# A change to a kernel

A Trainium2 kernel in raw Bass. Each change is traced through the code before it is run; then its result is given, and at the end why.

## The inputs

From the reference program:

~~~python
D_MODEL = 1024
BATCH = 1
SEQ = 1024
DEPTH = 1
CHUNK = 64
HEAD_DIM = 64
A_Q_HEADS = 8
A_KV_HEADS = 2
A_GROUP = A_Q_HEADS // A_KV_HEADS
WINDOW = 128
WIN_CHUNKS = WINDOW // CHUNK
KEY_SPAN = WIN_CHUNKS * CHUNK
B_HEADS = 4
B_V_DIM = 2 * HEAD_DIM
Q_BLOCK = 128
D_FF = 4 * D_MODEL
PLE_DIM = 256
NUM_BUCKETS = 32
MAX_DISTANCE = 128
N_BIAS_HEADS = A_Q_HEADS + B_HEADS
A_Q_W = A_Q_HEADS * HEAD_DIM
A_KV_W = A_KV_HEADS * HEAD_DIM
B_QK_W = B_HEADS * 2 * HEAD_DIM
B_V_W = B_HEADS * B_V_DIM
IN_W = A_Q_W + 2 * A_KV_W + 2 * B_QK_W + B_V_W
MIX_W = A_Q_W + B_V_W
EPS = 1e-6
kernel_name = "hybrid_swa_sink_diffattn_block"
_drawn_inputs = setup_inputs
def setup_inputs(seed: int = 0) -> dict:
    key = jax.random.key(seed)
    ks = jax.random.split(key, 20)
    f32 = jnp.float32
    nrm = lambda k, shape, s: jax.random.normal(k, shape, f32) * s
    gain = lambda k, shape: 1.0 + 0.05 * jax.random.normal(k, shape, f32)
    return {
        "x": nrm(ks[0], (BATCH, SEQ, D_MODEL), 1.0),
        "p": nrm(ks[1], (DEPTH, BATCH, SEQ, PLE_DIM), 1.0),
        "attn_norm_g": gain(ks[2], (DEPTH, D_MODEL)),
        "w_in": nrm(ks[3], (DEPTH, D_MODEL, IN_W), D_MODEL ** -0.5),
        "rel_bias": nrm(ks[4], (NUM_BUCKETS, N_BIAS_HEADS), 0.5),
        "sinks": nrm(ks[5], (DEPTH, A_Q_HEADS), 1.0),
        "lam_q1": nrm(ks[6], (DEPTH, HEAD_DIM), 0.1),
        "lam_k1": nrm(ks[7], (DEPTH, HEAD_DIM), 0.1),
        "lam_q2": nrm(ks[8], (DEPTH, HEAD_DIM), 0.1),
        "lam_k2": nrm(ks[9], (DEPTH, HEAD_DIM), 0.1),
        "subln_g": gain(ks[10], (DEPTH, B_V_DIM)),
        "w_out": nrm(ks[11], (DEPTH, MIX_W, D_MODEL), MIX_W ** -0.5),
        "mlp_norm_g": gain(ks[12], (DEPTH, D_MODEL)),
        "w_up": nrm(ks[13], (DEPTH, D_MODEL, D_FF), D_MODEL ** -0.5),
        "w_down": nrm(ks[14], (DEPTH, D_FF, D_MODEL), D_FF ** -0.5),
        "ple_norm_g": gain(ks[15], (DEPTH, D_MODEL)),
        "w_ple_gate": nrm(ks[16], (DEPTH, D_MODEL, D_MODEL), D_MODEL ** -0.5),
        "w_ple_proj": nrm(ks[17], (DEPTH, PLE_DIM, D_MODEL), PLE_DIM ** -0.5),
        "final_norm_g": gain(ks[18], (D_MODEL,)),
    }
def setup_inputs(seed=0):
    import zlib
    import numpy as np
    out = dict(_drawn_inputs(seed))
    spreads = {}
    factors = {'sinks': 8.0, 'lam_q1': 104.816, 'lam_k2': 101.248, 'ple_norm_g': 23.09, 'lam_k1': 2.943}
    for name, (base, spread) in spreads.items():
        noise = np.random.default_rng([zlib.crc32(name.encode()), seed]).standard_normal(out[name].shape)
        drawn = base * np.exp(spread * noise) if base else spread * noise
        out[name] = __import__('jax').numpy.asarray(drawn.astype(out[name].dtype))
    for name, factor in factors.items():
        out[name] = (out[name] * factor).astype(out[name].dtype)
    return out
~~~

## The kernel

This version passes the check below. Parts that the changes do not touch are left out, as marked.

~~~python
from contextlib import ExitStack
import numpy as np
import concourse.bass as bass
from concourse import mybir
ALU = mybir.AluOpType
ACT = mybir.ActivationFunctionType
F32 = mybir.dt.float32
F32R = mybir.dt.float32r
AX_X = mybir.AxisListType.X
P = 128
T = 1024
D = 1024
DT = D // P
TT = T // P
HALF = T // 2
HD = 64
A_HEADS, B_HEADS = 8, 4
CHUNKS = 8
# ... lines 19 to 28 left out
VA_BLOCK = {0: 13, 1: 19}
OUT0 = 24
# ... lines 31 to 43 stand in the diff
def k_block(h):
    return 1 if h == 0 else 3 * h + 1
# ... lines 46 to 95 left out
def build(nc, x, p, attn_norm_g, w_in, rel_bias, sinks, lam_q1, lam_k1, lam_q2, lam_k2, subln_g, w_out,
          mlp_norm_g, w_up, w_down, ple_norm_g, w_gate, w_ple, final_norm_g, onehot, out):
    ctx = ExitStack()
    with ctx:
# ... lines 100 to 104 left out
        def at(name, shape, dtype, offset):
            return nc.alloc_sbuf_tensor_at(name, shape, dtype, offset=offset)
        def sem(name):
            return ctx.enter_context(nc.semaphore(name))
        KB_ = 1024
        a_u = area(64 * KB_)
        a_h = area(36 * KB_)
        a_z = area(68 * KB_)
# ... lines 113 to 119 left out
        z_lo = at("z_lo", [P, DT * T], F32R, a_u)
        block_lo = [at(f"block_lo{n}", [P, T], F32R, a_u + (32 + 4 * n) * KB_) for n in range(8)]
# ... lines 122 to 146 left out
        q_hi = [at(f"q_hi{hh}", [P, T], F32R, a_z + o * KB_) for hh, o in enumerate((64, 20, 12, 64))]
        z_hi = at("z_hi", [P, DT * T], F32R, a_z)
        up_hi = at("up_hi", [P, 7 * 2 * T], F32R, a_z)
        block_hi = [at(f"block_hi{n}", [P, T], F32R, a_z + (56 + 4 * n) * KB_) for n in range(3)]
        t4_lo = at("t4_lo", [P, 2 * T], F32R, a_z + 56 * KB_)
        first_a12 = at("first_a12", [P, D], F32, a_z + 64 * KB_)
# ... lines 153 to 158 stand in the diff
        y_out = at("y_out", [P, TT * D], F32, a_z)
        w_raw = at("w_raw", [P, 2 * D], F32, a_ring)
        raw_x = [at("raw_x0", [P, D], F32, a_acc), at("raw_x1", [P, D], F32, a_sq)]
        w_hi = at("w_hi", [P, 2 * D], F32R, a_ring + 8 * KB_)
        w_lo = at("w_lo", [P, 2 * D], F32R, a_ring + 16 * KB_)
        rstd = at("rstd", [P, T], F32, a_rstd)
        diag = at("diag", [P, TT * P], F32, a_rstd)
        acc_mlp = at("acc_mlp", [P, T], F32, a_rstd)
        acc = at("acc", [P, T], F32, a_acc)
# ... lines 168 to 170 left out
        sqt = at("sqt", [P, T], F32, a_sq)
# ... lines 172 to 175 left out
        g_col = small("g_col", 33)
# ... lines 177 to 193 left out
        def bank(b, n=1):
            return ps[:, 512 * b:512 * (b + n)]
# ... lines 196 to 202 stand in the diff
            return (ORDER[k] + 1) * P
        def s_at(k, t):
# ... lines 205 to 219 left out
        raw_full = [sem("raw_full0"), sem("raw_full1")]
        hi_done, lo_done = sem("hi_done"), sem("lo_done")
        blk_done = sem("blk_done")
        ps_free = sem("ps_free")
# ... lines 224 to 259 left out
        act_hi, act_ok = sem("act_hi"), sem("act_ok")
        sq_t, sq_ok = sem("sq_t"), sem("sq_ok")
        z_pos, z_sq = sem("z_pos"), sem("z_sq")
        t_ok, s_dve, s_pool = sem("t_ok"), sem("s_dve"), sem("s_pool")
        op_hi, op_lo = sem("op_hi"), sem("op_lo")
        p_done, dn_free = sem("p_done"), sem("dn_free")
# ... lines 266 to 275 left out
        ple_done, gt_r, gt_s, gt_m = sem("ple_done"), sem("gt_r"), sem("gt_s"), sem("gt_m")
        h_gain = sem("h_gain")
        y_tr, y_act, y_dve = sem("y_tr"), sem("y_act"), sem("y_dve")
        half_mm, h_last, sq_last = sem("half_mm"), sem("h_last"), sem("sq_last")
# ... lines 280 to 282 left out
        def half_of(r):
            return slice(r * HALF, (r + 1) * HALF)
# ... lines 285 to 308 left out
        def up_product(c, n):
            return stage_block(2 * c, n)
        def product(c, n):
            return stage_block(2 * c + 1, n)
# ... lines 313 to 326 left out
        def down_bank(c, n, i):
            a, b, third, d = pairs_of(c)
            pair = ((a, d), (third, b))[n % 2][i // 2]
            return bank(2 * pair + i % 2)
        RAW = {B11: 0, T3: 1, B22: 2, B21: 3, T1: 4, T2: 5, T4: 6}
        B12_RAW, B11_LO = 1, 7
# ... lines 333 to 339 stand in the diff
        wup_v, wdown_v, wple_v = kview(w_up), kview(w_down), kview(w_ple)
        wout_a = w_out.rearrange("(k p) n -> p k n", p=HD)
        @block.sync
        def _(sp):
            def raw(s):
                return w_raw[:, s * D:(s + 1) * D].rearrange("p (k m) -> p k m", m=P)
            def load(b, s, src, wait=True):
                if wait:
                    sp.wait_ge(lo_done, b - 1)
                for k in range(0, DT, 4):
                    sp.dma_start(raw(s)[:, k:k + 4, :], src[:, k:k + 4, :]).then_inc(raw_full[s], 16)
            def load_in(b, col, wait=True):
                load(b, b % 2, win_v[:, :, col:col + P], wait)
            def load_v(hh):
                load_in(v_block(hh), 1792 + hh * P, wait=hh > 0)
            def load_k(hh):
                load_in(k_block(hh), 1280 + hh * P, wait=hh > 0)
# ... lines 357 to 452 left out
            def load_lo(c, i):
                m = stream(c, i)
                sp.dma_start(up_lo[:, m % 2 * 2 * T:(m % 2 + 1) * 2 * T].bitcast(F32), lo_save[i]).then_inc(lo_in[m % 2], 16)
# ... lines 456 to 466 left out
            sp.wait_ge(lo_done, OUT1 + 7)
            load_a11(0)
            sp.wait_ge(lo_done, OUT1 + 8)
# ... lines 470 to 476 left out
            for c in range(CHUNKS):
                g = 2 * c
                if c:
                    sp.wait_ge(blk_done, up_product(c, 0) + 1 - DONE0)
# ... lines 481 to 488 stand in the diff
                    load_lo(c, 3)
                else:
                    sp.wait_ge(b22_lo, 4)
                    save_lo(3, up_lo[:, 2 * T:4 * T])
                sp.wait_ge(lo_done, up_product(c, 3) + 1)
                if c == 0:
                    sp.wait_ge(sq_ok, 2 * DT + 1)
                load_a22(g + 1)
                sp.wait_ge(lo_done, up_product(c, 4) + 1)
                load_a21(g + 1)
                sp.wait_ge(blk_done, up_product(c, 3) + 1 - DONE0)
                if c == 0:
                    sp.wait_ge(lo_saved[2], 16)
                    sp.wait_ge(lo_saved[4], 16)
# ... lines 503 to 508 stand in the diff
                        sp.wait_ge(lo_saved[n], 16)
                load_lo(c + 1, 0)
                sp.wait_ge(blk_done, up_product(c, 6) + 1 - DONE0)
                load_lo(c + 1, 1)
                sp.wait_ge(s_pool, 2 * g + 4)
                sp.wait_ge(s_dve, 2 * g + 4)
                load_a11(g + 2)
                sp.wait_ge(lo_done, product(c, 4) + 1)
                load_a21(g + 2)
                sp.wait_ge(lo_done, product(c, 5) + 1)
# ... lines 519 to 540 stand in the diff
            sp.wait_ge(blk_done, GATE0 - DONE0)
            sp.dma_start(p_raw[:, :].rearrange("q (t m) -> q t m", m=PLE),
# ... lines 543 to 550 left out
            for t in range(TT - 1):
# ... lines 552 to 555 left out
                sp.dma_start(out[0, t * P:(t + 1) * P, :], y_out[:, t * D:(t + 1) * D]).then_inc(y_out_sp, 16)
            sp.wait_ge(y_out_sp, 16 * (TT - 1))
        @block.gpsimd
        def _(pool):
# ... lines 560 to 662 left out
            slot = [w_raw[:, 0:D], w_raw[:, D:2 * D]]
            def raw_lo(b, raw):
                s = b % 2
                pool.wait_ge(hi_done, b + 1)
                nc.gpsimd.tensor_tensor(w_lo[:, s * D:(s + 1) * D], raw, w_hi[:, s * D:(s + 1) * D].bitcast(F32),
                                        ALU.subtract).then_inc(lo_done, 1)
            def sum_s2(g):
                pool.wait_ge(s_dve, 2 * g + 1)
                pool.wait_ge(lo_done, stage_block(g, 0) + 1)
                nc.gpsimd.tensor_tensor(slot[0], s_sum[:, :], slot[0], ALU.subtract).then_inc(s_pool, 1)
            def sum_s4(g):
                x = 1 - a22_slot(g)
                pool.wait_ge(raw_x_full[x], 32 * (g + 1))
                pool.wait_ge(lo_done, stage_block(g, 2) + 1)
                a12 = raw_x[x] if g else first_a12
                nc.gpsimd.tensor_tensor(s_sum[:, :], a12[:, :], slot[0], ALU.subtract).then_inc(s_pool, 1)
            add_square(DT - 1)
            for j in range(DT):
                if j < DT - 2:
                    split_lo(OUT1 + j + 2, j % 2)
                elif j == DT - 2:
                    raw_lo(MLP0, slot[0])
                if j == DT - 1:
# ... lines 686 to 700 stand in the diff
                if c:
                    raw_lo(up_product(c, 0), slot[0])
                    sum_s2(g)
                    raw_lo(up_product(c, 1), s_sum[:, :])
                raw_lo(up_product(c, 2), slot[0])
# ... lines 706 to 708 left out
                else:
                    raw_lo(up_product(c, 3), a12[:, :])
# ... lines 711 to 713 left out
                raw_lo(up_product(c, 4), slot[1])
# ... lines 715 to 721 stand in the diff
                sum_s2(g)
                raw_lo(product(c, 1), s_sum[:, :])
                raw_lo(product(c, 2), slot[0])
                sum_s4(g)
# ... lines 726 to 745 stand in the diff
                pool.wait_ge(pw_hi, j + 1)
                w = slice(2 * s * P, (2 * s + 2) * P)
                nc.gpsimd.tensor_tensor(ple_lo[:, 2 * T + 2 * s * P:2 * T + (2 * s + 2) * P], pw_raw[:, w],
                                        ple_hi[:, 2 * T + 2 * s * P:2 * T + (2 * s + 2) * P].bitcast(F32),
                                        ALU.subtract).then_inc(pw_lo, 1)
# ... lines 751 to 763 left out
        def _(act):
# ... lines 765 to 768 left out
            slot = [w_raw[:, 0:D], w_raw[:, D:2 * D]]
# ... lines 770 to 948 left out
            def slot_hi(b, s, n):
                act.wait_ge(raw_full[s], raw_count(n))
                raw_hi(b, slot[s])
# ... lines 952 to 963 left out
            for n, j in enumerate(OUT_ORDER):
# ... lines 965 to 973 left out
                if n % 2 == 0:
# ... lines 975 to 977 left out
                    nc.scalar.activation(b12_bank(j), h[:, j * T + HALF:(j + 1) * T], ACT.Copy,
                                         scale=g_col[:, 8 + j:9 + j]).then_inc(b12_ok, 1)
# ... lines 980 to 995 left out
            def round_block(dst, raw, ready, n):
                act.wait_ge(ready, n)
                nc.scalar.copy(dst[:, :], raw).then_inc(op_hi, 1)
            def square_hidden(c, m, raw, to):
                act.wait_ge(z_pos, 4 * c + m + 1)
                nc.scalar.activation(to, raw[:, :], ACT.Square).then_inc(z_sq, 1)
            def round_down(c, n, ready, count):
                if n >= 3:
                    act.wait_ge(blk_done, product(c, n - 3) + 1 - DONE0)
                _, _, third, d = pairs_of(c)
# ... lines 1006 to 1010 left out
            def copy_first(c):
                a, b, _, _ = pairs_of(c)
                act.wait_ge(blk_done, up_product(c, 0) + 1 - DONE0)
                if c:
                    act.wait_ge(dn_free, 32 * (c - 1) + 30)
                    nc.scalar.copy(bank(2 * b, 2), bank(2 * a, 2)).then_inc(up_copied, 1)
                else:
                    nc.scalar.copy(bank(2 * a, 2), bank(2 * b, 2)).then_inc(up_copied, 1)
            def copy_third(c):
# ... lines 1020 to 1025 stand in the diff
                last = c == CHUNKS - 1
                if c:
                    sum_hi(up_product(c, 1), s_sum[:, :], s_dve, 2 * g + 1)
                copy_first(c)
                if c:
                    sum_hi(up_product(c, 2), slot[0], s_pool, 2 * g + 1)
# ... lines 1032 to 1036 left out
                sum_hi(up_product(c, 5), s_sum[:, :], s_pool, 2 * g + 2)
                square_hidden(c, 0, r11, r11[:, :])
                if c == 0:
                    act.wait_ge(lo_saved[4], 16)
# ... lines 1041 to 1048 stand in the diff
                _, _, _, d = pairs_of(c)
                square_hidden(c, 2, r12, bank(2 * d, 2))
                round_down(c, 1, t_ok, 4 * c + 2)
                sum_hi(product(c, 1), s_sum[:, :], s_dve, 2 * g + 1)
                round_down(c, 2, t_ok, 4 * c + 3)
                square_hidden(c, 3, r21, r21[:, :])
                sum_hi(product(c, 2), slot[0], s_pool, 2 * g + 1)
                round_down(c, 3, z_sq, 4 * c + 2)
                sum_hi(product(c, 3), s_sum[:, :], s_pool, 2 * g + 2)
                round_down(c, 4, t_ok, 4 * c + 3)
                sum_hi(product(c, 4), slot[1], s_dve, 2 * g + 2)
# ... lines 1060 to 1092 stand in the diff
                act.wait_ge(pw_full[s], 8 * (j - s + 2))
                nc.scalar.copy(ple_hi[:, 2 * T + 2 * s * P:2 * T + (2 * s + 2) * P],
                               pw_raw[:, 2 * s * P:(2 * s + 2) * P]).then_inc(pw_hi, 1)
            for s in range(2):
                split_pw_hi(s, s, wait=False)
            act.wait_ge(ple_tr, 1)
            nc.scalar.copy(ple_hi[:, 0:T], bank(4, 2)).then_inc(ple_hi_ok, 1)
            take_rstd(3, 6)
            act.wait_ge(ple_tr, 2)
            nc.scalar.copy(ple_hi[:, T:2 * T], bank(6, 2)).then_inc(ple_hi_ok, 1)
            def sigmoid(n, s):
                act.wait_ge(gt_r, n + 1)
# ... lines 1105 to 1116 stand in the diff
                        final_gain(2 * i + s - 2)
            sigmoid(DT - 2, 0)
            for j in range(DT - 4, DT - 1):
                final_gain(j)
            for r in range(2):
                act.wait_ge(gt_r, DT + r)
                tj = temp[1][:, half_of(r)]
                nc.scalar.activation(tj, tj, ACT.Sigmoid).then_inc(gt_s, 1)
                act.wait_ge(h_last, r + 1)
                nc.scalar.activation(temp[0][:, half_of(r)],
                                     h[:, (DT - 1) * T + r * HALF:(DT - 1) * T + (r + 1) * HALF], ACT.Copy,
                                     scale=g_col[:, 24 + DT - 1:24 + DT]).then_inc(h_gain, 1)
            for t in Y_ACT:
                act.wait_ge(pow_ok, 4 + t // 4)
                act.wait_ge(y_tr, t + 1)
                nc.scalar.activation(y_out[:, t * D:(t + 1) * D], y_banks(t), ACT.Copy,
                                     scale=rs8[:, t:t + 1]).then_inc(y_act, 1)
# ... lines 1134 to 1137 left out
        def _(pe):
# ... lines 1139 to 1145 left out
            def wblock(b, pair, xh, xl, ready=None, base_=0, hooks=None):
                s = b % 2
                pe.wait_ge(lo_done, b + 1)
                for k in range(DT):
                    if hooks and k in hooks:
                        hooks[k]()
                    if ready is not None:
                        pe.wait_ge(ready, base_ + k + 1)
                    w0 = s * D + k * P
                    mm = passes(w_hi[:, w0:w0 + P], w_lo[:, w0:w0 + P], xh, xl, k, pair, k == 0, k == DT - 1)
                mm.then_inc(blk_done, 1)
            def half_step(bank_, s, half, k, xh, xl, first, last):
                w0 = s * D + k * P
                wh, wl = w_hi[:, w0:w0 + P], w_lo[:, w0:w0 + P]
                x0 = slice(k * T + half * HALF, k * T + (half + 1) * HALF)
                if xh is None:
                    xh, xl, x0 = u_hi[half], u_lo[half], slice(k * HALF, (k + 1) * HALF)
                for n, (w, xx) in enumerate(((wh, xh), (wh, xl), (wl, xh))):
                    mm = nc.tensor.matmul(bank(bank_), w, xx[:, x0], start=(first and n == 0), stop=(last and n == 2))
                return mm
            def half_block(s, half, ks, xh=None, xl=None, pair=None):
                pair = 2 * s if pair is None else pair
                for k in ks:
                    mm = half_step(pair + half, s, half, k, xh, xl, k == 0, k == DT - 1)
                return mm
# ... lines 1171 to 1237 left out
            def score_b(u):
# ... lines 1239 to 1245 left out
                for c in range(0, n, HALF):
                    w = min(HALF, n - c)
                    for m, (qq, kk) in enumerate(((qh, kh), (ql, kh), (qh, kl))):
                        for t in range(2):
                            rows, s0 = slice(t * HD, (t + 1) * HD), s_at(k, t) + c
# ... lines 1251 to 1281 left out
            def score_a(v):
# ... lines 1283 to 1297 left out
                for jj in range(2):
                    for g in range(2):
                        rows, c = slice(g * HD, (g + 1) * HD), s_a(v) + g * HALF + jj * 256
# ... lines 1301 to 1365 left out
            def part_a(q):
# ... lines 1367 to 1376 left out
                for n in o_share(q - 12):
                    j, step = o_step(n)
# ... lines 1379 to 1409 left out
            def sums(n, bank_, squares, missing=0):
                pe.wait_ge(sq_ok, (DT + 1) * n + DT - missing)
                for t in range(TT):
                    o = bank_ * 512 + t
                    mm = nc.tensor.matmul(ps[:, o:o + 1], squares[:, t * P:(t + 1) * P], ones[:, 0:1], start=True,
                                          stop=True)
                mm.then_inc(stat, 1)
            def step(o, w0, s, xh, xl, first, last, onto=False):
                wh, wl = w_hi[:, s * D + w0:s * D + w0 + P], w_lo[:, s * D + w0:s * D + w0 + P]
                for m, (w, xx) in enumerate(((wh, xh), (wh, xl), (wl, xh))):
                    mm = nc.tensor.matmul(o, w, xx, start=(first and m == 0), stop=(last and m == 2),
                                          skip_group_check=onto)
                return mm
# ... lines 1423 to 1460 left out
            def products(c, n):
                b = product(c, n)
                x = (B11, T1, T2, B22, T3, T4, B21)[n]
                xh, xl = block_hi[n % 3], block_lo[RAW[x] if n else B11_LO]
                pe.wait_ge(lo_done, b + 1)
                pe.wait_ge(op_lo, 7 * c + n + 1)
                for i in range(4):
                    if n < 2 and i in (0, 2):
                        if (n, i) == (0, 2):
                            pe.wait_ge(op_lo, 7 * c + 2)
                        elif (n, i) == (1, 0):
                            pe.wait_ge(t_ok, 4 * c + 4)
                        else:
                            pe.wait_ge(z_pos, 4 * c + (1, 4)[n])
                    elif n in (2, 3, 4, 5):
                        pe.wait_ge(dn_free, 32 * c + 4 * (n - 2) + i + 1)
                    elif n == 6:
                        pe.wait_ge(dn_free, 32 * c + 16 + 2 * i + 2)
                    for kk in range(2):
# ... lines 1480 to 1495 stand in the diff
                        pe.wait_ge(t_lo, 16)
                        sums(1, 5, acc_mlp)
                    if (c, n) == (0, 3):
                        up_products(c, n, range(1))
                        spread(2, 4)
# ... lines 1501 to 1531 stand in the diff
                mm.then_inc(ple_done, 1)
            def turn_ple(k):
# ... lines 1534 to 1537 left out
                mm.then_inc(ple_tr, 1)
            def turn_second():
# ... lines 1540 to 1550 stand in the diff
            pe.wait_ge(ple_lo_ok, 2)
            ple(0, 0, free=False)
            ple(1, 1, free=False)
            for j in range(2, DT - 2):
                gate_block(j)
                ple(j, j % 2)
# ... lines 1557 to 1563 stand in the diff
                    mm = nc.tensor.transpose(ps[:, o + j * P:o + (j + 1) * P], src, ident[:, :])
                return mm
# ... lines 1566 to 1576 stand in the diff
                    mm = nc.tensor.matmul(ps[:, 6 * 512 + TT + t:6 * 512 + TT + t + 1], sqt[:, t * P:(t + 1) * P],
                                          ones[:, 0:1], start=True, stop=True)
# ... lines 1579 to 1583 left out
            pe.wait_ge(gt_r, DT + 1)
# ... lines 1585 to 1595 left out
        def _(dve):
# ... lines 1597 to 1717 left out
            def lo_a(v):
                j0 = 2 * (v % 2)
                hi, lo = u_tokens(u_hi, v // 2, j0, j0 + 2), u_tokens(u_lo, v // 2, j0, j0 + 2)
# ... lines 1721 to 1723 left out
            def take_out(j, half):
                b = JOB_BANK[f"O{j}", half]
                hj = h[:, j * T + half * HALF:j * T + (half + 1) * HALF]
# ... lines 1727 to 1822 left out
            for hh in range(B_HEADS):
                for k in range(TT):
                    if (hh, k) == (3, 7):
                        dve.wait_ge(bias_ok, 3)
# ... lines 1827 to 1845 stand in the diff
                diagonals(n)
                dve.wait_ge(rstd_ok, n)
            def gained_rest(x, i, j, half, out_at, hi_ok, n, out_ok):
                o = up_hi_at(x) + i * HALF
                dve.wait_ge(hi_ok, n)
                nc.vector.scalar_tensor_tensor(out=up_lo[:, out_at:out_at + HALF],
                                               in0=h[:, j * T + half * HALF:j * T + (half + 1) * HALF],
                                               scalar=g_col[:, 8 + j:9 + j], in1=up_hi[:, o:o + HALF].bitcast(F32),
                                               op0=ALU.mult, op1=ALU.subtract).then_inc(out_ok, 1)
            def token_sum(i, n):
                x = T_ORDER[n]
                out = bank(T_BANK[x])
                g0, g4 = g_col[:, 8 + i:9 + i], g_col[:, 12 + i:13 + i]
# ... lines 1859 to 1883 left out
            def sum_s1(g):
                x = a22_slot(g)
                dve.wait_ge(raw_full[1], raw_count(g))
                dve.wait_ge(raw_x_full[x], 32 * (g + 1))
                if g:
                    dve.wait_ge(lo_done, stage_block(g - 1, 5 if g % 2 else 3) + 1)
                nc.vector.tensor_tensor(s_sum[:, :], w_raw[:, D:2 * D], raw_x[x][:, :], ALU.add).then_inc(s_dve, 1)
# ... lines 1891 to 1895 left out
            def first_s2():
                dve.wait_ge(s_dve, 1)
                dve.wait_ge(lo_done, MLP0 + 1)
                nc.vector.tensor_tensor(w_raw[:, 0:D], s_sum[:, :], w_raw[:, 0:D], ALU.subtract).then_inc(s_pool, 1)
# ... lines 1900 to 1903 left out
            for n, j in enumerate(OUT_ORDER):
# ... lines 1905 to 1913 left out
                else:
                    for m in range(1, 4):
# ... lines 1916 to 1927 stand in the diff
                for i in range(4):
                    gained_rest(B21, i, i + 4, 0, i * HALF, b21_hi, i + 1, b21_lo)
                dve.wait_ge(stat, 1)
                mean_square(2, ps[:, 5 * 512:5 * 512 + TT])
                dve.wait_ge(blk_done, up_product(0, 1) + 1 - DONE0)
# ... lines 1933 to 1935 left out
            def plus_third(c, to, n):
                a, b, third, d = pairs_of(c)
                dve.wait_ge(blk_done, up_product(c, n) + 1 - DONE0)
                dve.wait_ge(up_third, c + 1)
                if c:
                    dve.wait_ge(dn_free, 32 * c)
                nc.vector.tensor_tensor(bank(2 * to, 2), bank(2 * b, 2), block_raw[RAW[T4]][:, :], ALU.subtract
                                        ).then_inc(up_sum, 1)
            def hidden(c, m, pair, half, raw):
                z = bank(2 * pair, 2).rearrange("p (i t) -> p i t", t=HALF)
                to = raw[:, :].rearrange("p (i t) -> p i t", t=HALF)
                r = rstd[:, half_of(half)].unsqueeze(1).to_broadcast([P, 2, HALF])
                nc.vector.scalar_tensor_tensor(out=to, in0=z, scalar=0.0, in1=r, op0=ALU.max,
                                               op1=ALU.mult).then_inc(z_pos, 1)
            def rest(count, lo, raw, hi):
                dve.wait_ge(op_hi, count)
                nc.vector.tensor_tensor(block_lo[lo][:, :], raw, hi[:, :].bitcast(F32), ALU.subtract).then_inc(op_lo, 1)
            def rest_of(c, n):
                _, _, third, d = pairs_of(c)
# ... lines 1955 to 1959 left out
            def gather(c, n):
                d0 = 32 * c + 4 * n if n < 5 else 32 * c + 4 * n + 4
                for i in range(4):
# ... lines 1963 to 1982 left out
                    for hq in to:
                        nc.vector.tensor_tensor(hq, o, hq, ALU.add).then_inc(dn_free, 1)
            for c in range(CHUNKS):
                a, b, third, d = pairs_of(c)
                g = 2 * c
                last = c == CHUNKS - 1
# ... lines 1989 to 1992 left out
                    dve.wait_ge(rstd_ok, 2)
# ... lines 1994 to 2019 stand in the diff
                block_sum(third2, r22[:, :], d2)
                dve.wait_ge(t_ok, 4 * c + 2)
                block_sum(block_raw[RAW[T3]][:, :], third2, r11[:, :])
                rest_of(c, 1)
                dve.wait_ge(blk_done, up_product(c, 6) + 1 - DONE0)
                hidden(c, 3, b, 0, r21)
                rest_of(c, 2)
                dve.wait_ge(z_sq, 4 * c + 4)
# ... lines 2028 to 2035 left out
                rest_of(c, 5)
# ... lines 2037 to 2048 stand in the diff
                nc.vector.tensor_tensor(ple_lo[:, k * T:(k + 1) * T], bank(4 + 2 * k, 2),
                                        ple_hi[:, k * T:(k + 1) * T].bitcast(F32), ALU.subtract).then_inc(ple_lo_ok, 1)
            def gate(j, s):
# ... lines 2052 to 2058 stand in the diff
                dve.wait_ge(gt_m, j + 1)
                nc.vector.tensor_tensor(hj, hj, tj, ALU.add).then_inc(ps_free, 1)
            for j in range(DT - 2):
                gate(j, j % 2)
            gate(DT - 2, 0)
# ... lines 2064 to 2070 stand in the diff
                hj = h[:, (DT - 1) * T + r * HALF:(DT - 1) * T + (r + 1) * HALF]
                dve.wait_ge(gt_s, DT + r)
                dve.wait_ge(ple_done, DT)
# ... lines 2074 to 2080 stand in the diff
                c = slice(4 * r, 4 * r + 4)
                dve.wait_ge(stat, 4 + r)
                nc.vector.scalar_tensor_tensor(out=mean[:, c], in0=ps[:, 6 * 512 + TT + 4 * r:6 * 512 + TT + 4 * r + 4],
                                               scalar=1.0 / D, in1=mean_b[:, c], op0=ALU.mult,
                                               op1=ALU.add).then_inc(mean_ok, 1)
            def scaled_out(t):
                dve.wait_ge(pow_ok, 4 + t // 4)
                dve.wait_ge(y_tr, t + 1)
                nc.vector.tensor_scalar(y_out[:, t * D:(t + 1) * D], y_banks(t), rs8[:, t:t + 1], None,
                                        ALU.mult).then_inc(y_dve, 1)
# ... lines 2091 to 2093 left out
            nc.vector.tensor_scalar(mean_b[:, :], ps[:, 6 * 512:6 * 512 + TT], 1.0 / D, EPS, ALU.mult,
                                    ALU.add).then_inc(part_ok, 1)
# ... lines 2096 to 2123 left out
~~~

## The check

Each version is built for the chip and then run in the instruction-level simulator with its race detector on. The run must end, and the outputs must be finite and agree with the reference within bounds. A version can fail by a data race, a semaphore race, a deadlock, NaN or inf, wrong values, a read of memory that it has not written, or a refusal by the build. The simulator fills memory that was never written with NaN and refuses most reads of bytes that still belong to an earlier tile. The race detector takes semaphore waits and drains, with what follows from them, as order. Queue order serves between TensorE's matmuls and transposes, except in the row-tile case below; on another engine it does not order a compute instruction's write after an earlier compute instruction's read, whatever the distance. It also counts as data races, when nothing orders them, two engines on one PSUM bank and 32-partition quadrant, reads included; two matmuls from different row tiles of one tiling mode into one bank and quadrant; and two Pool instructions in which different Q7 cores both read or both write the same 16 partitions, the cores being counted from each operand's start partition. A wait on an engine's compute instruction covers its earlier compute instructions. Most reads of SBUF or PSUM bytes last written under another tensor's name are refused, padding included.

## Change 1, to the kernel above

~~~diff
--- before.py
+++ after.py
@@ -31,13 +31,16 @@
 OUT1 = OUT0 + DT
 MLP0 = OUT1 + DT
 LAST_STAGE = 2 * CHUNKS - 1
-GATE0 = MLP0 + 7 * LAST_STAGE + 4
+GATE0 = MLP0 + 14 * CHUNKS
 DONE0 = MLP0 - 2
 ORDER = (0, 7, 1, 6, 2, 5, 3, 4)
 B11, T1, T2, B22, T3, T4, B21 = range(7)
 UP = (B11, T1, T2, B21, T3, B22, T4)
 STREAMED = (B11, T1, B21, B22, T4)
 OUT_ORDER = (0, 4, 1, 5, 2, 6, 3, 7)
+DN0 = 32 * (CHUNKS - 1)
+PIECES = [(e, 1, DN0 + 13 + e) for e in range(4)] + [(4 + i, 1, DN0 + 18 + 2 * i) for i in range(4)]
+PIECES += [(4 + i, 0, DN0 + 25 + i) for i in range(4)] + [(e, 0, DN0 + 29 + e) for e in range(4)]
 Y_DVE, Y_ACT = (2, 4, 6), (0, 1, 3, 5, 7)
 def v_block(h):
     return 0 if h == 0 else 3 * h
@@ -153,6 +156,8 @@
         s_sum = at("s_sum", [P, D], F32, a_h + 32 * KB_)
         ple_hi = at("ple_hi", [P, 2 * T + 4 * P], F32R, a_z + 32 * KB_)
         ple_lo = at("ple_lo", [P, 2 * T + 4 * P], F32R, a_z + 42 * KB_)
+        acc_g = at("acc_g", [P, T], F32, a_z + 42 * KB_)
+        sq_g = at("sq_g", [P, T], F32, a_z + 46 * KB_)
         p_raw = at("p_raw", [P, TT * PLE], F32, a_z + 52 * KB_)
         pw_raw = at("pw_raw", [P, 4 * P], F32, a_z + 60 * KB_)
         temp = [at("temp0", [P, T], F32, a_z + 64 * KB_), at("temp1", [P, T], F32, a_h + 32 * KB_)]
@@ -196,7 +201,7 @@
         def b12_bank(i):
             return bank((2, 3, 2, 5)[i])
         def y_banks(t):
-            return bank((0, 4, 2)[t % 3], 2)
+            return bank((2, 4, 0)[t % 3], 2)
         def x_banks(t):
             return bank((4, 6, 0, 2, 4, 6, 4, 6)[t], 2)
         def keys_b(k):
@@ -333,7 +338,6 @@
         T_BANK = {T1: 0, T3: 1, T2: 4, T4: 5}
         T_ORDER = (T1, T3, T2, T4)
         r11, r12, r22, r21 = (block_raw[n] for n in (RAW[B11], B12_RAW, RAW[B22], RAW[B21]))
-        LAST = 7 * (CHUNKS - 1)
         def kview(w):
             return w.rearrange("(k p) n -> p k n", p=P)
         win_v, wout_v, wgate_v = kview(w_in), kview(w_out), kview(w_gate)
@@ -481,8 +485,6 @@
                     load_lo(c, 2)
                 sp.wait_ge(s_pool, 2 * g + 2)
                 sp.wait_ge(s_dve, 2 * g + 2)
-                if c == CHUNKS - 1:
-                    break
                 load_a11(g + 1)
                 if c:
                     sp.wait_ge(blk_done, up_product(c, 1) + 1 - DONE0)
@@ -503,6 +505,8 @@
                 load_lo(c, 4)
                 sp.wait_ge(lo_done, up_product(c, 6) + 1)
                 load_a12(g + 1)
+                if c == CHUNKS - 1:
+                    break
                 sp.wait_ge(blk_done, up_product(c, 5) + 1 - DONE0)
                 if c == 0:
                     for n in (0, 1, 3):
@@ -519,22 +523,11 @@
                 load_a22(g + 2)
                 sp.wait_ge(lo_done, product(c, 6) + 1)
                 load_a12(g + 2)
-            def load_last(n):
-                rows = wdown_v[:, 4 * (CHUNKS - 1):4 * CHUNKS, 2 * n * P:2 * (n + 1) * P]
-                sp.dma_start(w_raw[:, (n % 2) * D:(n % 2 + 1) * D].rearrange("p (k m) -> p k m", m=2 * P), rows
-                             ).then_inc(raw_full[n % 2], 32)
-            load_last(0)
-            sp.wait_ge(blk_done, up_product(CHUNKS - 1, 1) + 1 - DONE0)
-            load_lo(CHUNKS - 1, 3)
-            sp.wait_ge(lo_done, up_product(CHUNKS - 1, 4) + 1)
-            load_last(1)
-            sp.wait_ge(blk_done, up_product(CHUNKS - 1, 3) + 1 - DONE0)
-            load_lo(CHUNKS - 1, 4)
-            for n in range(2, 4):
-                sp.wait_ge(lo_done, product(CHUNKS - 1, n - 2) + 1)
-                load_last(n)
-            for s in range(2):
-                load(GATE0 + s, s, wgate_v[:, :, s * P:(s + 1) * P])
+            sp.wait_ge(s_pool, 4 * CHUNKS)
+            sp.wait_ge(s_dve, 4 * CHUNKS)
+            load(GATE0, 0, wgate_v[:, :, 0:P], wait=False)
+            sp.wait_ge(lo_done, product(CHUNKS - 1, 4) + 1)
+            load(GATE0 + 1, 1, wgate_v[:, :, P:2 * P], wait=False)
             def load_pw(j, s):
                 sp.dma_start(pw_raw[:, 2 * s * P:(2 * s + 2) * P].rearrange("p (k m) -> p k m", m=P),
                              wple_v[:, :, bass.ds(j * P, P)]).then_inc(pw_full[s], 16)
@@ -686,15 +679,21 @@
                     raw_lo(MLP0 + 1, s_sum[:, :])
                 add_square(DT + j)
             def square(b, j, n, clears):
-                pool.wait_ge(ps_free, DT + j + 1)
-                pool.wait_ge(sq_ok, DT + n + clears)
+                pool.wait_ge(ps_free, j + 1)
+                pool.wait_ge(sq_ok, 2 * DT + n + clears)
                 hj = h[:, bass.ds(j * T, T)]
                 nc.gpsimd.tensor_tensor(sqt[:, :], hj, hj, ALU.mult).then_inc(sq_t, 1)
-                pool.wait_ge(sq_t, DT + n + 1)
+                pool.wait_ge(sq_t, 2 * DT + n + 1)
                 nc.gpsimd.tensor_tensor(acc[:, :], acc[:, :], sqt[:, :], ALU.add).then_inc(sq_ok, 1)
             def clear_acc(stats):
                 pool.wait_ge(stat, stats)
                 nc.gpsimd.memset(acc[:, :], 0.0).then_inc(sq_ok, 1)
+            def add_pieces(q):
+                for n in range(4 * q, 4 * q + 4):
+                    a = acc_g[:, half_of(PIECES[n][1])]
+                    pool.wait_ge(sq_t, 2 * DT + n + 1)
+                    pool.wait_ge(sq_ok, 2 * DT + 2 + n)
+                    nc.gpsimd.tensor_tensor(a, a, sq_g[:, half_of(n % 2)], ALU.add).then_inc(sq_ok, 1)
             for c in range(CHUNKS):
                 g = 2 * c
                 a22, a12 = raw_x[a22_slot(g)], raw_x[1 - a22_slot(g)] if c else first_a12
@@ -715,7 +714,8 @@
                 raw_lo(up_product(c, 5), s_sum[:, :])
                 raw_lo(up_product(c, 6), a22[:, :])
                 if c == CHUNKS - 1:
-                    break
+                    pool.wait_ge(blk_done, up_product(c, 6) + 1 - DONE0)
+                    nc.gpsimd.memset(acc_g[:, :], 0.0).then_inc(sq_ok, 1)
                 g += 1
                 a22, a12 = raw_x[a22_slot(g)], raw_x[1 - a22_slot(g)]
                 raw_lo(product(c, 0), slot[0])
@@ -726,20 +726,13 @@
                 raw_lo(product(c, 3), s_sum[:, :])
                 raw_lo(product(c, 4), slot[1])
                 raw_lo(product(c, 5), a22[:, :])
+                if c == CHUNKS - 1:
+                    add_pieces(0)
                 raw_lo(product(c, 6), a12[:, :])
-            def add_tile(e):
-                pool.wait_ge(sq_t, 2 * DT + e + 1)
-                pool.wait_ge(sq_ok, 2 * DT + 2 + e)
-                nc.gpsimd.tensor_tensor(acc[:, :], acc[:, :], sqt[:, :], ALU.add).then_inc(sq_ok, 1)
-            nc.gpsimd.memset(acc[:, :], 0.0).then_inc(sq_ok, 1)
-            for n in range(4):
-                raw_lo(product(CHUNKS - 1, n), slot[n % 2])
-                if n:
-                    add_tile(2 * n - 2)
-                    add_tile(2 * n - 1)
             for s in range(2):
+                add_pieces(1 + s)
                 raw_lo(GATE0 + s, slot[s])
-                add_tile(DT - 2 + s)
+            add_pieces(3)
             clear_acc(2)
             root(3)
             def split_pw_lo(j, s):
@@ -1020,6 +1013,15 @@
                 _, _, third, _ = pairs_of(c)
                 act.wait_ge(blk_done, up_product(c, 1) + 1 - DONE0)
                 nc.scalar.copy(block_raw[RAW[T4]][:, :], bank(2 * third, 2)).then_inc(up_third, 1)
+            def gate_pieces(q):
+                for n in range(4 * q, 4 * q + 4):
+                    e, r, final = PIECES[n]
+                    o = slice(e * T + r * HALF, e * T + (r + 1) * HALF)
+                    act.wait_ge(dn_free, final)
+                    nc.scalar.activation(z_hi[:, o], h[:, o], ACT.Copy, scale=g_col[:, 16 + e:17 + e]).then_inc(act_hi, 1)
+                    if n >= 2:
+                        act.wait_ge(sq_ok, 2 * DT + 1 + n)
+                    nc.scalar.activation(sq_g[:, half_of(n % 2)], h[:, o], ACT.Square).then_inc(sq_t, 1)
             for c in range(CHUNKS):
                 g = 2 * c
                 a22, a12 = a22_slot(g), 1 - a22_slot(g)
@@ -1041,8 +1043,6 @@
                 round_down(c, 0, z_sq, 4 * c + 1)
                 sum_hi(up_product(c, 6), raw_x[a22][:, :], raw_x_full[a22], 32 * (g + 1))
                 square_hidden(c, 1, r22, r22[:, :])
-                if last:
-                    break
                 g += 1
                 a22, a12 = a22_slot(g), 1 - a22_slot(g)
                 slot_hi(product(c, 0), 0, g)
@@ -1060,33 +1060,15 @@
                 round_down(c, 5, t_ok, 4 * c + 4)
                 sum_hi(product(c, 5), raw_x[a22][:, :], raw_x_full[a22], 32 * (g + 1))
                 round_down(c, 6, z_sq, 4 * c + 4)
+                if last:
+                    gate_pieces(0)
                 sum_hi(product(c, 6), raw_x[a12][:, :], raw_x_full[a12], 32 * (g + 1))
-                slot_hi(up_product(c + 1, 0), 0, g + 1)
-            round_block(block_hi[1], r22[:, :], z_sq, 4 * CHUNKS - 2)
-            slot_hi(product(CHUNKS - 1, 0), 0, LAST_STAGE)
-            square_hidden(CHUNKS - 1, 2, r12, r12[:, :])
-            round_block(block_hi[2], r12[:, :], z_sq, 4 * CHUNKS - 1)
-            slot_hi(product(CHUNKS - 1, 1), 1, LAST_STAGE)
-            square_hidden(CHUNKS - 1, 3, r21, r21[:, :])
-            round_block(block_lo[RAW[T1]], r21[:, :], z_sq, 4 * CHUNKS)
-            def gained_hi(e):
-                act.wait_ge(ps_free, e + 1)
-                nc.scalar.activation(z_hi[:, e * T:(e + 1) * T], h[:, e * T:(e + 1) * T], ACT.Copy,
-                                     scale=g_col[:, 16 + e:17 + e]).then_inc(act_hi, 1)
-            def square_tile(e):
-                act.wait_ge(sq_ok, 2 * DT + 2 + e)
-                nc.scalar.activation(sqt[:, :], h[:, e * T:(e + 1) * T], ACT.Square).then_inc(sq_t, 1)
-            for e in range(DT):
-                gained_hi(e)
-                square_tile(e)
-                if e == 1:
-                    slot_hi(product(CHUNKS - 1, 2), 0, LAST_STAGE + 1)
-                if e == 3:
-                    slot_hi(product(CHUNKS - 1, 3), 1, LAST_STAGE + 1)
-                if e == 5:
-                    slot_hi(GATE0, 0, LAST_STAGE + 2)
-                if e == 7:
-                    slot_hi(GATE0 + 1, 1, LAST_STAGE + 2)
+                if not last:
+                    slot_hi(up_product(c + 1, 0), 0, g + 1)
+            for s in range(2):
+                gate_pieces(1 + s)
+                slot_hi(GATE0 + s, s, LAST_STAGE + 1)
+            gate_pieces(3)
             def split_pw_hi(j, s, wait=True):
                 if wait:
                     act.wait_ge(ple_done, j - 1)
@@ -1105,12 +1087,12 @@
                 tj = temp[s][:, :]
                 nc.scalar.activation(tj, tj, ACT.Sigmoid).then_inc(gt_s, 1)
             def final_gain(j):
-                act.wait_ge(sq_t, 3 * DT + j + 1)
+                act.wait_ge(sq_t, 4 * DT + j + 1)
                 hj = h[:, j * T:(j + 1) * T]
                 nc.scalar.activation(hj, hj, ACT.Copy, scale=g_col[:, 24 + j:25 + j]).then_inc(h_gain, 1)
             for i in range(DT // 2 - 1):
                 for s in range(2):
-                    slot_hi(GATE0 + 2 * i + s + 2, s, LAST_STAGE + 3 + i)
+                    slot_hi(GATE0 + 2 * i + s + 2, s, LAST_STAGE + 2 + i)
                     sigmoid(2 * i + s, s)
                     split_pw_hi(2 * i + s + 2, s)
                     if 2 * i + s >= 2:
@@ -1480,16 +1462,6 @@
                         mm = step(down_bank(c, n, i), kk * HALF + i * P, b % 2, xh[:, half_of(kk)], xl[:, half_of(kk)],
                                   n in (0, 1, 5, 6) and kk == 0, kk == 1, n in (2, 3, 4))
                     mm.then_inc(p_done if i < 3 else blk_done, 1)
-            def last_tile(e, row, halves, kks=range(2)):
-                b = product(CHUNKS - 1, e // 2)
-                hi = ((block_hi[0], block_hi[2]), (block_lo[RAW[T1]], block_hi[1]))[row]
-                lo = ((block_lo[B11_LO], block_lo[B12_RAW]), (block_lo[RAW[B21]], block_lo[RAW[B22]]))[row]
-                for half in halves:
-                    for kk in kks:
-                        k = 2 * row + kk
-                        mm = step(bank(2 * (e % 4) + half), k * 2 * P + e % 2 * P, b % 2, hi[half][:, half_of(kk)],
-                                  lo[half][:, half_of(kk)], k == 0, k == 3)
-                return mm
             for c in range(CHUNKS):
                 for n in range(7):
                     if (c, n) == (0, 2):
@@ -1501,31 +1473,12 @@
                         up_products(c, n, range(1, 2))
                     else:
                         up_products(c, n)
-                if c < CHUNKS - 1:
-                    for n in range(7):
-                        products(c, n)
-            pe.wait_ge(lo_done, product(CHUNKS - 1, 0) + 1)
-            pe.wait_ge(op_lo, LAST + 3)
-            for e in range(2):
-                pe.wait_ge(z_pos, 4 * (CHUNKS - 1) + 1 + e)
-                last_tile(e, 0, range(2))
-                last_tile(e, 1, range(1, 2))
-            pe.wait_ge(op_lo, LAST + 4)
-            for e in range(2):
-                last_tile(e, 1, range(1)).then_inc(blk_done if e else p_done, 1)
-            for e in range(2, DT):
-                if e % 2 == 0:
-                    pe.wait_ge(lo_done, product(CHUNKS - 1, e // 2) + 1)
-                if e < 4:
-                    pe.wait_ge(z_pos, 4 * (CHUNKS - 1) + 1 + e)
-                else:
-                    pe.wait_ge(ps_free, e - 3)
-                last_tile(e, 0, range(2))
-                last_tile(e, 1, range(2)).then_inc(blk_done if e % 2 else p_done, 1)
+                for n in range(7):
+                    products(c, n)
             def ple(j, s, free=True):
                 pe.wait_ge(pw_lo, j + 1)
                 if free:
-                    pe.wait_ge(ps_free, DT + j - 1)
+                    pe.wait_ge(ps_free, j - 1)
                 for k in range(2):
                     w0 = 2 * T + (2 * s + k) * P
                     mm = passes(ple_hi[:, w0:w0 + P], ple_lo[:, w0:w0 + P], ple_hi, ple_lo, k, 4 + 2 * s, k == 0, k == 1)
@@ -1540,11 +1493,24 @@
                 pe.wait_ge(rstd_ok, 3)
                 turn_ple(1)
             def gate_block(j, ready=None, hooks=None):
-                pe.wait_ge(ps_free, DT + j - 1 if j >= 2 else 5 + j)
-                wblock(GATE0 + j, 2 * (j % 2), z_hi, z_lo, ready, 0, hooks)
-            gate_block(0, act_ok)
-            sums(2, 6, acc)
+                if j >= 2:
+                    pe.wait_ge(ps_free, j - 1)
+                else:
+                    pe.wait_ge(dn_free, DN0 + (26, 30)[j])
+                wblock(GATE0 + j, 2 - 2 * (j % 2), z_hi, z_lo, ready, 0, hooks)
+            def first_gate():
+                pe.wait_ge(lo_done, GATE0 + 1)
+                pe.wait_ge(dn_free, DN0 + 26)
+                for half, ks in ((1, range(DT)), (0, (4, 5, 6, 7, 0, 1, 2, 3))):
+                    for n, k in enumerate(ks):
+                        pe.wait_ge(act_ok, n + 1 + (0 if half else DT))
+                        mm = half_step(2 + half, GATE0 % 2, half, k, z_hi, z_lo, n == 0, n == DT - 1)
+                mm.then_inc(blk_done, 1)
+            first_gate()
+            pe.wait_ge(dn_free, DN0 + 28)
+            sums(2, 6, acc_g, missing=-DT)
             pe.wait_ge(ple_in, 16)
+            pe.wait_ge(dn_free, DN0 + 32)
             turn_ple(0)
             pe.wait_ge(mean_ok, 3)
             gate_block(1, hooks={3: lambda: spread(3, 6), 5: turn_second})
@@ -1557,7 +1523,7 @@
             gate_block(DT - 2)
             ple(DT - 2, 0)
             def turn_y(t, js):
-                o = (0, 4, 2)[t % 3] * 512
+                o = (2, 4, 0)[t % 3] * 512
                 pe.wait_ge(h_gain, DT + t // 4)
                 for j in js:
                     src = h[:, j * T + t * P:j * T + (t + 1) * P] if j < DT - 1 else temp[0][:, t * P:(t + 1) * P]
@@ -1566,11 +1532,11 @@
             ple(DT - 1, 1)
             pe.wait_ge(lo_done, GATE0 + DT)
             ws = (GATE0 + DT - 1) % 2
-            half_block(ws, 0, range(DT), z_hi, z_lo, 2).then_inc(half_mm, 1)
-            half_block(ws, 1, range(0, 4), z_hi, z_lo, 2)
+            half_block(ws, 0, range(DT), z_hi, z_lo, 0).then_inc(half_mm, 1)
+            half_block(ws, 1, range(0, 4), z_hi, z_lo, 0)
             pe.wait_ge(gt_m, DT)
-            sums(3, 6, acc, missing=1)
-            half_block(ws, 1, range(4, DT), z_hi, z_lo, 2).then_inc(half_mm, 1)
+            sums(3, 6, acc, missing=1 - DT)
+            half_block(ws, 1, range(4, DT), z_hi, z_lo, 0).then_inc(half_mm, 1)
             def last_sums(r):
                 pe.wait_ge(sq_last, r + 1)
                 for t in range(4 * r, 4 * r + 4):
@@ -1827,19 +1793,14 @@
                     step_b(hh, k)
             for v in range(N_SLOT):
                 step_a(v)
-            def residual(e):
-                hj = h[:, e * T:(e + 1) * T]
-                if e % 2:
-                    dve.wait_ge(blk_done, product(CHUNKS - 1, e // 2) + 1 - DONE0)
-                else:
-                    dve.wait_ge(p_done, 21 * (CHUNKS - 1) + e // 2 + 1)
-                nc.vector.tensor_tensor(hj, bank(2 * (e % 4), 2), hj, ALU.add).then_inc(ps_free, 1)
-            def gained_lo(j, g0, n):
-                dve.wait_ge(act_hi, n + 1)
-                nc.vector.scalar_tensor_tensor(out=z_lo[:, bass.ds(j * T, T)], in0=h[:, bass.ds(j * T, T)],
-                                               scalar=g_col[:, bass.ds(g0 + j, 1)],
-                                               in1=z_hi[:, bass.ds(j * T, T)].bitcast(F32), op0=ALU.mult,
-                                               op1=ALU.subtract).then_inc(act_ok, 1)
+            def gate_rest(q):
+                for n in range(4 * q, 4 * q + 4):
+                    e, r, _ = PIECES[n]
+                    o = slice(e * T + r * HALF, e * T + (r + 1) * HALF)
+                    dve.wait_ge(act_hi, n + 1)
+                    nc.vector.scalar_tensor_tensor(out=z_lo[:, o], in0=h[:, o], scalar=g_col[:, 16 + e:17 + e],
+                                                   in1=z_hi[:, o].bitcast(F32), op0=ALU.mult,
+                                                   op1=ALU.subtract).then_inc(act_ok, 1)
             def token_norm(n, bank_):
                 dve.wait_ge(stat, n - 1)
                 mean_square(n, ps[:, bank_ * 512:bank_ * 512 + TT])
@@ -1916,12 +1877,6 @@
                         token_sum(j - 4, m)
                     for m in range(1, 4):
                         sum_rest(j - 4, m)
-            def gained_lo(j, g0, n):
-                dve.wait_ge(act_hi, n + 1)
-                nc.vector.scalar_tensor_tensor(out=z_lo[:, bass.ds(j * T, T)], in0=h[:, bass.ds(j * T, T)],
-                                               scalar=g_col[:, bass.ds(g0 + j, 1)],
-                                               in1=z_hi[:, bass.ds(j * T, T)].bitcast(F32), op0=ALU.mult,
-                                               op1=ALU.subtract).then_inc(act_ok, 1)
             def first_blocks():
                 dve.wait_ge(blk_done, up_product(0, 0) + 1 - DONE0)
                 dve.wait_ge(lo_saved[0], 16)
@@ -1994,26 +1949,15 @@
                 plus_third(c, d, 2)
                 dve.wait_ge(blk_done, up_product(c, 3) + 1 - DONE0)
                 hidden(c, 0, a, 0, r11)
-                if not last:
-                    sum_s1(g + 1)
+                sum_s1(g + 1)
                 rest_of(c, 0)
                 dve.wait_ge(up_sum, 2 * c + 1)
                 plus_third(c, third, 4)
                 dve.wait_ge(up_sum, 2 * c + 2)
                 hidden(c, 1, third, 1, r22)
-                if last:
-                    dve.wait_ge(z_sq, 4 * c + 2)
-                    rest(LAST + 2, RAW[B22], r22[:, :], block_hi[1])
                 dve.wait_ge(blk_done, up_product(c, 5) + 1 - DONE0)
                 hidden(c, 2, d, 1, r12)
                 dve.wait_ge(z_sq, 4 * c + 3)
-                if last:
-                    rest(LAST + 3, B12_RAW, r12[:, :], block_hi[2])
-                    dve.wait_ge(blk_done, up_product(c, 6) + 1 - DONE0)
-                    hidden(c, 3, b, 0, r21)
-                    dve.wait_ge(z_sq, 4 * c + 4)
-                    rest(LAST + 4, RAW[B21], r21[:, :], block_lo[RAW[T1]])
-                    break
                 d2, third2 = bank(2 * d, 2), bank(2 * third, 2)
                 block_sum(d2, d2, r11[:, :])
                 dve.wait_ge(t_ok, 4 * c + 1)
@@ -2037,12 +1981,16 @@
                 gather(c, 3)
                 rest_of(c, 6)
                 gather(c, 4)
-                sum_s1(g + 2)
+                if not last:
+                    sum_s1(g + 2)
+                else:
+                    gate_rest(0)
                 gather(c, 5)
+                if last:
+                    gate_rest(1)
                 gather(c, 6)
-            for e in range(DT):
-                residual(e)
-                gained_lo(e, 16, e)
+            for q in range(2, 4):
+                gate_rest(q)
             token_norm(3, 6)
             for k in range(2):
                 dve.wait_ge(ple_hi_ok, k + 1)
@@ -2052,7 +2000,7 @@
                 tj = temp[s][:, :]
                 hj = h[:, bass.ds(j * T, T)]
                 dve.wait_ge(blk_done, GATE0 - DONE0 + j + 1)
-                nc.vector.tensor_tensor(tj, bank(2 * s, 2), rstd[:, :], ALU.mult).then_inc(gt_r, 1)
+                nc.vector.tensor_tensor(tj, bank(2 - 2 * s, 2), rstd[:, :], ALU.mult).then_inc(gt_r, 1)
                 dve.wait_ge(gt_s, j + 1)
                 dve.wait_ge(ple_done, j + 1)
                 nc.vector.tensor_tensor(tj, bank(4 + 2 * s, 2), tj, ALU.mult).then_inc(gt_m, 1)
@@ -2064,7 +2012,7 @@
             def last_gate(r):
                 c = slice(r * HALF, (r + 1) * HALF)
                 dve.wait_ge(half_mm, r + 1)
-                nc.vector.tensor_tensor(temp[1][:, half_of(r)], bank(2 + r), rstd[:, c],
+                nc.vector.tensor_tensor(temp[1][:, half_of(r)], bank(r), rstd[:, c],
                                         ALU.mult).then_inc(gt_r, 1)
             def last_residual(r):
                 tj = temp[1][:, half_of(r)]
@@ -2074,7 +2022,7 @@
                 nc.vector.tensor_tensor(tj, bank(6 + r), tj, ALU.mult).then_inc(gt_m, 1)
                 dve.wait_ge(gt_m, DT + r)
                 nc.vector.tensor_tensor(hj, hj, tj, ALU.add).then_inc(h_last, 1)
-                dve.wait_ge(sq_ok, 3 * (DT + 1) + DT - 1)
+                dve.wait_ge(sq_ok, 3 * (DT + 1) + 2 * DT - 1)
                 dve.wait_ge(h_last, r + 1)
                 nc.vector.tensor_tensor(sqt[:, r * HALF:(r + 1) * HALF], hj, hj, ALU.mult).then_inc(sq_last, 1)
             def last_mean(r):
~~~

### Trace

1. Hunks in order.
- Constants: `GATE0 = MLP0 + 14 * CHUNKS`; new `DN0`, `PIECES`.
- SBUF: `acc_g` at a_z+42K, `sq_g` at a_z+46K, 4 KB each. `y_banks` order becomes (2, 4, 0). `LAST` is removed.
- SP: chunk 7 no longer stops half way; it stops after `load_a12(g + 1)`. `load_last` goes, and the gate loads get `s_pool`, `s_dve` and `lo_done` waits.
- Pool: `square` counts are shifted; `add_pieces` and a memset of `acc_g` are added; `add_tile` goes.
- ACT: `gate_pieces`; the special end of chunk 7 goes; `raw_count` indices and `final_gain` move.
- PE: `last_tile` goes, `products` run for all chunks; `first_gate`, gate pairs 2-2s, `sums(2, 6, acc_g, missing=-DT)`, the last half blocks in banks 0 and 1.
- DVE: `residual` and `gained_lo` go; `gate_rest`, new gate banks, and an `sq_ok` wait.

2. Block numbers. MLP0 = 24+8+8 = 40, so GATE0 = 152, slot 0. `product(7, 6)` = 40+7·15+6 = 151, so the gate blocks follow directly. The wait `GATE0 - DONE0` = 152-38 = 114 equals `product(7, 6) + 1 - DONE0`. `first_gate` adds one to `blk_done`, and `gate(0)` waits 115. This agrees.

3. Raw slots. Does `load(GATE0, 0, ..., wait=False)` overwrite live bytes? `sum_s4(15)` is the last Pool reader of `slot[0]` and raises `s_pool` to 32, after `lo_done` of block 2. `s_dve` reaches 32 with two sums in each of 16 stages. Slot 1 is last read for `product(7, 4)` (`slot[1]`, block 149), and SP waits for its `lo_done`. Blocks 5 and 6 come from `raw_x`. Each stage gives one load per slot, so stage 15 is index 15, GATE0 is 16 and GATE0+2 is `LAST_STAGE + 2`. The indices match.

4. Does SP leave loads out in chunk 7? a11, a22, a21 and a12 of stage 15 all stand before the new `break`, and so does `load_lo(c, 4)`. Only chunk-8 loads are skipped, with `sum_s1(g + 2)` and `slot_hi(up_product(c + 1, 0), ...)` guarded to match.

5. `sq_ok`. The old `add_tile` waited 18+e, so the memset makes 18. Piece n waits 18+n and the sixteenth makes 34. `sums(2, ..., missing=-8)` waits 18+8+8 = 34. `clear_acc(2)` makes 35. `square` gained 8 in its wait, as the total gained 8. The last `sums` waits 27+8+7 = 42 = 35+7, and `last_residual` waits 27+16-1 = 42. All agree.

6. `sq_t`, `act_hi`, `act_ok`, `ps_free`. `sq_t` runs 17 to 32 over the pieces; `final_gain` waits 33+j, right. `act_hi` and `act_ok` start from 0 in the old text (`n + 1`, `base_` 0) and now go to 16. Removing `residual` takes 8 from `ps_free`; `square`, `ple` and `gate_block` each lose DT. Call arguments of `square` are left out but unchanged.

7. Are the final values in `PIECES` right? `gather` has d0 = DN0+4n for n < 5 and DN0+24, +28 for n = 5, 6, so gather 4 gives eight increments. Products 1 and 3 share banks, as do 0, 2 and 4, and 5 and 6 start afresh. By the Winograd sums, the (e, 1) quadrant ends with T1+B22 at gather 3 (13+e), (4+i, 1) with gather 4 (18+2i after both adds), (4+i, 0) with T4 (25+i), and (e, 0) with B21 (29+e). The body of `gather` is left out; the counts fit.

8. Memory of the pieces. `z_hi` (0-32K), `acc_g` (42-46K) and `sq_g` (46-50K) lie over `up_hi` (0-56K). Can PE still be reading it? The memset waits for `up_product(7, 6)`. ACT waits for `dn_free` of chunk 7, which follows products and so all up products in PE order. `block_hi` begins at 56K and is untouched. `z_lo` (a_u 0-32K) is clear of `block_lo` (a_u+32K on), which products 5 and 6 still read. `rest_of(c, 6)` precedes `gate_rest(0)`, so the raw blocks are finished too.

9. Two-half reuse of `sq_g`. Piece n >= 2 waits `sq_ok` 17+n; piece n-2 raises it to 18+(n-2)+1 = 17+n. Each half is read by Pool before it is overwritten. `acc_g` is written in full by the memset before the first add.

10. Later `ple_lo` (42-52K) overwrites `acc_g` and `sq_g`. DVE writes after `token_norm(3)`, behind `stat` 2, which PE sets after its read and after all Pool adds. Pool's own read of `raw_x` at a_acc before `clear_acc` is ordered by the round trip Pool, `sq_ok`, PE, `stat`, Pool. DVE's later `h` and `diag` writes come behind the same `stat` wait.

11. Deadlock through the memset: Pool waits for up product 6 before giving product 0. PE needs for up 6 its own `lo_done`, already given, chunk-7 sums by ACT and DVE, and SP's `load_lo(c, 4)`, which waits for no Pool work behind the memset. DVE reaches `hidden(c, 2)` without Pool's stage-15 blocks: `sum_s1(15)` waits only `stage_block(14, 5)`. No cycle.

12. Deadlock at the end. ACT: round_down 6, pieces 0, hi of product 6, pieces 1, GATE0, pieces 2, GATE0+1, pieces 3. Pool has the same order after product 5. Pieces 0 need gather 3, which precedes `rest_of(c, 6)` on DVE. `gate_rest(0)` follows gather 4 and needs only pieces 0. `gate_rest(1)` follows gather 5 and needs pieces 1, which need gather 4. Pieces 2 need gather 5 and pieces 3 gather 6. PE products 5 and 6 need `lo_done` values given before the matching pieces. Everything advances.

13. PSUM. `first_gate` writes banks 3 and 2 after DN0+26, gate 1 banks 0-1 after 30, `sums` bank 6 after 28, `turn_ple(0)` banks 4-5 after 32. That requires third = 1, a = 0, b = 3, d = 2 in chunk 7. `pairs_of` is left out. Printed lines support the roles: `copy_first` waits 30 of the chunk before, `plus_third` waits `32 * c` for d, and chunk 0 uses banks 4-5 for `sums` and `spread`. The first pair is not provable here. The Trainium skill's PSUM page calls one bank × quadrant touched by two engines at once a collision, so a wrong pair, when nothing orders the accesses, would be a race; nothing printed shows one.

14. `first_gate` groups: bank 3 runs k = 0..7, waiting `act_ok` 1..8; bank 2 runs 4,5,6,7,0,1,2,3, waiting 9..16. That is the order of `PIECES`. Start is at n == 0, stop at n == 7, one group per bank, which meets the PSUM page's rule on first matmuls clearing a bank. DVE reads `bank(2 - 2 * s, 2)`, matching `2 - 2 * (j % 2)`.

15. Tail. Gate 7 uses banks 0-1, freed by gate 5 (`ple(7)` waits `ps_free` 6), and `last_gate` reads `bank(r)`. `turn_y` and `y_banks` swap together, so t = 0 takes banks 2-3, those of gate 6, as before. Closed.

16. Weighing. No fault is met in the printed lines. The riskiest access is `first_gate` into banks 2-3 while gather 6 still runs; `pe.wait_ge(dn_free, DN0 + 26)` closes it if third is pair 1. The other risk is a special case for the last chunk in unprinted lines. The forecast is a pass.

Verdict before the run: it passes the check (chance of passing: 80 in 100).

### Result

The version passed the check. It also gave the right result on a Trainium2 chip.

## Why change 1 passed

A near version failed with a data race:

~~~text
RaceCondition: Single-core race (core 0)
WRITE(w_raw_135) without proper synchronization with prior op READ(w_raw_135) which is DVE instruction #882, but this WRITE is only synchronized with DVE instructions through #874. The current op is SDMA packets on HWDGE queue of SP (qSPDynamicHW) engines 0,1,2,3,4,5,6,7,8,9,10,11,12,13,14,15 (#242 on engine 0).
Prior Instruction I-11221 : DVE TensorTensor wait:S[s_dve]>=31 out=[dt.float32@w_raw_135_set+1024:[[2048, 128], [1, 1024]]] in=[dt.float32@raw_x0_136_set:[[1024, 128], [1, 1024]], dt.float32@w_raw_135_set:[[2048, 128], [1, 1024]]] op=AluOpType.subtract  update:S[s_dve]++1
[cut]
~~~

From that version to this one:

~~~diff
--- before.py
+++ after.py
@@ -525,4 +525,5 @@
                 load_a12(g + 2)
             sp.wait_ge(s_pool, 4 * CHUNKS)
+            sp.wait_ge(s_dve, 4 * CHUNKS)
             load(GATE0, 0, wgate_v[:, :, 0:P], wait=False)
             sp.wait_ge(lo_done, product(CHUNKS - 1, 4) + 1)
~~~

The tightest place is the first gate load: `load(GATE0, 0, wgate_v[:, :, 0:P], wait=False)` overwrites slot 0 of `w_raw` and has no wait of its own. ACT reads that slot in stage 15 too, but its reads are done before `sum_s4(15)` through `hi_done` and `lo_done`. Two other engines have reads to wait for. Pool's `sum_s4(15)` subtracts `slot[0]` and brings `s_pool` to 32. A DVE sum, whose body is left out, reads the same slot and brings `s_dve` to 32. The Pool count does not imply the DVE count, because `sum_s4` waits on `raw_x_full` and `lo_done`, not on `s_dve`.

In chunks 0 to 6 `load_a11(g + 2)` stands behind `s_pool` and `s_dve` at `2 * g + 4`. For chunk 7, g = 14, that is 32, but the `break` skips those lines, so both waits must be written again.

The near version has only the `s_pool` wait. Its message shows the DVE instruction waiting `S[s_dve]>=31`, reading `w_raw_135` from its start and raising `s_dve` by 1, so to 32. The SP transfer writes `w_raw` ordered only through DVE #874, while the read is #882; it is likely the GATE0 load. The added `sp.wait_ge(s_dve, 4 * CHUNKS)` covers that read. The deciding rule, from the message, is that a DMA write needs synchronization with an engine's earlier read of the same bytes.

The trace in hindsight. The forecast was right. Step 3 decided it: it has both waits and the count of 32, but names only "the last Pool reader of `slot[0]`". The DVE read that needs the `s_dve` wait, shown by the message, is missing, so that line was counted rather than explained. Step 16 ranked `first_gate` riskier.

Step 11 is false in "waits only `stage_block(14, 5)`": `sum_s1(15)` also waits `raw_full[1]` and `raw_x_full[x]` at 32·16 = 512. In the printed lines SP issues those loads after waits on `lo_done` of up products 3 and 4, on `s_pool` and `s_dve` at 30 and on `blk_done` of up product 1. None of these needs Pool work behind the memset, so no cycle follows.

Steps 7 and 13 rested on the left-out bodies of `gather` and `pairs_of`, and step 11 on that of `up_products`. The pass settles these doubts for the simulator; the correct chip result is separate evidence.

To carry over. When a loop's last trip now leaves before its guarded buffer refill and another load takes over the buffer, list every engine that still reads it and check that the new load waits on each one's final count, as with `s_pool` and `s_dve` here, or on a count that implies its reads are done, as `s_pool` does for ACT's.
